# A change to a kernel

A Trainium2 kernel in raw Bass. Each change is traced through the code before it is run; then its result is given, and at the end why.

## The inputs

From the reference program:

~~~python
D_MODEL = 1024
BATCH = 1
SEQ = 512
DEPTH = 2
HEAD_DIM_ATTN = 64
N_HEADS_SB = 8
N_HEADS_DIL = 8
WIDTH_SB = N_HEADS_SB * HEAD_DIM_ATTN
WIDTH_DIL = N_HEADS_DIL * HEAD_DIM_ATTN
ATTN_WIDTH = WIDTH_SB + WIDTH_DIL
DIL_CONFIGS = ((128, 1), (512, 4), (2048, 16))
Q_BLOCK = 128
NUM_BUCKETS = 32
MAX_DISTANCE = 2048
N_HEADS_MLSTM = 8
HEAD_DIM_MLSTM = D_MODEL // N_HEADS_MLSTM
MLSTM_WIDTH = N_HEADS_MLSTM * HEAD_DIM_MLSTM
MLSTM_CHUNK = 128
CONV_WIDTH = 4
FORGET_BIAS_LO = 3.0
FORGET_BIAS_HI = 6.0
D_FF = 2816
N_EVEN = (DEPTH + 1) // 2
N_ODD = DEPTH // 2
EPS = 1e-6
RMS_EPS = 1e-6
LN_EPS = 1e-5
MIX_WIDTH = D_MODEL
POOL_WIDTH = MIX_WIDTH // 2
POOL_WINDOWS = (2, 4, 8, 16)
POOL_GROUPS = len(POOL_WINDOWS)
POOL_GROUP_DIM = POOL_WIDTH // POOL_GROUPS
SSM_WIDTH = MIX_WIDTH - POOL_WIDTH
SSM_GROUP_DIM = 16
SSM_GROUPS = SSM_WIDTH // SSM_GROUP_DIM
SSM_STATE = 64
DT_MIN = 0.001
DT_MAX = 0.1
CONV_CHANNELS = D_MODEL
CONV_KERNEL = 31
N_EVEN_2 = (DEPTH + 1) // 2
def setup_inputs(seed=0):
    out = dict(first_inputs(seed))
    for name, value in second_inputs(seed + 1).items():
        if name != "x":
            out[name + "_2"] = value
    return out
def setup_inputs(seed=0):
    import zlib
    import numpy as np
    out = dict(_drawn_inputs(seed))
    spreads = {}
    factors = {'mlstm_head_g': 21.919,
     'even_norm_2': 3.741,
     'pool_scale_2': 7.115,
     'ssm_log_dt_2': 41.688,
     'ssm_a_re_2': 64.0,
     'ssm_a_im_2': 37.752,
     'ssm_b_re_2': 55.376,
     'ssm_b_im_2': 50.432,
     'ssm_c_re_2': 54.648,
     'ssm_c_im_2': 51.72,
     'odd_norm_2': 4.361,
     'conv_b_2': 22.722,
     'conv_ln_g_2': 18.569,
     'conv_ln_b_2': 51.012}
    for name, (base, spread) in spreads.items():
        noise = np.random.default_rng([zlib.crc32(name.encode()), seed]).standard_normal(out[name].shape)
        drawn = base * np.exp(spread * noise) if base else spread * noise
        out[name] = jnp.asarray(drawn.astype(out[name].dtype))
    for name, factor in factors.items():
        out[name] = (out[name] * factor).astype(out[name].dtype)
    return out
~~~

## The kernel

This version passes the check below. Parts that the changes do not touch are left out, as marked.

~~~python
from contextlib import ExitStack
import numpy as np
import concourse.bass as bass
from concourse import mybir
F32 = mybir.dt.float32
F32R = mybir.dt.float32r
ALU = mybir.AluOpType
ACT = mybir.ActivationFunctionType
AX = mybir.AxisListType
P = 128
T = 512
D = 1024
KD = D // P
# ... lines 14 to 17 left out
RING = 4
SLOT = KD * P
AHEAD = RING - 1
# ... lines 21 to 27 left out
NSTATE_T = 16
STEP = 4
CH = 2 * 16
NCH = T // STEP
TWO_PI = 6.2831845
ROUND = 12582912.0
# ... lines 34 to 54 left out
BLOCKS = _b
SPLIT = {}
# ... lines 57 to 59 left out
    SPLIT[_name] = _c
# ... lines 61 to 82 left out
NVEC = _c
GCOL = {"ffn0.pre": 0, "ffn0.post": 8, "attn.pre": 16, "attn.post": 24, "ffn1.pre": 32, "ffn1.post": 40,
        "ffn2.pre": 48, "ffn2.post": 56, "mlstm.pre": 64, "mlstm.post": 72, "ffn3.pre": 80, "ffn3.post": 88,
        "even.pre": VEC["even_norm"], "odd.pre": VEC["odd_norm"], "final": VEC["final_norm"]}
C_ID, C_TRI, C_ONE, C_INV = 0, P, 2 * P, 3 * P
NCONST = C_INV + 64
def skewed(scratch):
# ... lines 90 to 96 stand in the diff
            return ctx.enter_context(nc.semaphore(name))
        def chunks(ap, n=None):
            return ap.rearrange("p (a n) -> p a n", n=n or T)
        def at(buf, i):
            return buf[:, bass.ds(i, 1), :].rearrange("p a n -> p (a n)")
        base = (nc.sbuf_base + 31) // 32 * 32
        X, XH, XL, HF, MIX = 0, 4096, 8192, 12288, 16384
        RAW = MIX + 24576
        WH = RAW + RING * SLOT
        REST = WH + RING * SLOT
        def place(name, col, cols, dtype=F32):
# ... lines 108 to 111 left out
        xs = place("xs", XH, 8192)
# ... lines 113 to 127 left out
        cst_sb = sb("consts", NCONST)
        vec = sb("vecs", (NVEC + 7) // 8 * 8)[:, 0:NVEC]
# ... lines 130 to 135 left out
        gain = sb("gain", 17 * NSTATE_T)
# ... lines 137 to 145 left out
        inv_d = sb("inv_d", 8)[:, 0:1]
# ... lines 147 to 149 left out
        def unused():
            spare_next[0] += 1
            return spare_cols[:, spare_next[0] - 1:spare_next[0]]
        x_sq, root, rate_post, rate_pre, both = (cols[:, 4 * j:4 * j + 4] for j in range(5))
        diag_post, diag_pre = std, acc
        gauge = chunks(xs[:, :])
# ... lines 156 to 168 left out
        cos_f, sin_f, dec_f = (region(8192 + NSTATE_T * NCH * j, NSTATE_T * NCH) for j in range(3))
        ut_f = region(14336, NSTATE_T * NCH)
        lag_f = [region(16384 + 2048 * q, 2048) for q in range(2)]
# ... lines 172 to 178 left out
        banks = ctx.enter_context(nc.psum_tensor("banks", [P, 8, T], F32))
        lin = [banks[:, i, :] for i in range(4)]
        ps_n = banks[:, 7, :]
        w_loaded = [sem(f"w_loaded{i}") for i in range(RING)]
# ... lines 183 to 212 left out
        xn_ready = sem("xn_ready")
# ... lines 214 to 218 left out
        prep_pe = sem("prep_pe")
        strip_line = sem("strip_line")
        strip_out = sem("strip_out")
# ... lines 222 to 233 stand in the diff
        u_in = sem("u_in")
# ... lines 235 to 241 stand in the diff
        y_made = sem("y_made")
        y_taken = sem("y_taken")
        y_out = sem("y_out")
# ... lines 245 to 279 left out
        e_loaded = sem("e_loaded")
# ... lines 281 to 292 left out
        iota_ready = sem("iota_ready")
# ... lines 294 to 320 left out
        def high_part(act, name, s, k=0):
            if isinstance(k, int) and BLK[name] + k + s + AHEAD >= BLOCKS:
                return
            slot = (s + AHEAD) % RING
            act.wait_ge(w_loaded[slot], 16 * (BLK[name] // RING + (s + AHEAD) // RING + 1) + 4 * k)
            act.activation(wh[:, slot, :], raw[:, slot, :], ACT.Copy).then_inc(w_hi, 1)
        def low_part(pool, name, s, k=0):
            if isinstance(k, int) and BLK[name] + k + s + AHEAD >= BLOCKS:
                return
            slot = (s + AHEAD) % RING
            pool.wait_ge(w_hi, BLK[name] + s + AHEAD + 1 + k)
            pool.tensor_tensor(wl[:, slot, :], raw[:, slot, :], wh_f[:, slot, :],
                               ALU.subtract).then_inc(w_split, 1)
        def first_high(act, b):
            act.wait_ge(w_loaded[b], 16)
            act.activation(wh[:, b, :], raw[:, b, :], ACT.Copy).then_inc(w_hi, 1)
        def first_low(eng, b):
            eng.wait_ge(w_hi, b + 1)
            eng.tensor_tensor(wl[:, b, :], raw[:, b, :], wh_f[:, b, :], ALU.subtract).then_inc(w_split, 1)
# ... lines 340 to 346 left out
        def split_high(act, key, section=None):
            for c in range(KD):
                act.wait_ge(t_ready, TNO[key] + c + 1)
                act.activation(xh[:, c, :], hf[:, c, :], ACT.Copy).then_inc(hi_ready, 1)
                if c == 4 and section:
                    high_part(act, section, 0)
        def split_low(pool, key, section=None):
            for c in range(KD):
                pool.wait_ge(hi_ready, SPLIT[key] + c + 1)
                if c == 3 and key in ("ffn1", "ffn2", "ffn3"):
                    pool.wait_ge(cols_summed, EVENT[key + ".pre"] + 1)
                pool.tensor_tensor(xl[:, c, :], hf[:, c, :], xh_f[:, c, :], ALU.subtract).then_inc(xn_ready, 1)
                if c == 4 and section:
                    low_part(pool, section, 0)
        DT, XR, PHI, R_, EM, SER, MASK, E1, SI, S2, CO, NR, NI, KRE, KIM, DEN, TA, TB = range(0, 288, 16)
        NMX, LSUM, RL = 288, 296, 304
        def col(c, n=16):
            return small[:, c:c + n]
# ... lines 365 to 376 left out
        def strip_scalar(act):
            act.wait_ge(prep_pe, 1)
            act.activation(lines[0:HEADS, :].rearrange("p (a n) -> p a n", a=2),
                           banks[0:HEADS, 4:6, 0:320], ACT.Copy).then_inc(prep_act, 1)
# ... lines 381 to 389 left out
        def rates_scalar(act):
# ... lines 391 to 393 left out
            act.activation(col(SI), col(PHI), ACT.Sin, scale=TWO_PI).then_inc(prep_exp, 1)
            act.activation(col(S2), col(PHI), ACT.Sin, scale=TWO_PI / 2).then_inc(prep_exp, 1)
        chain = [0]
        def link(dve, ins):
            chain[0] += 1
            ins.then_inc(prep, 1)
            dve.wait_ge(prep, chain[0])
        def prep_vector(dve):
# ... lines 402 to 406 left out
            dve.memset(unused(), 0.0).then_inc(h_lo, 2)
            dve.memset(unused(), 0.0).then_inc(h_mul, 2)
        def credits_vector(dve):
            dve.memset(unused(), 0.0).then_inc(conv_act, 2)
            dve.memset(unused(), 0.0).then_inc(tap_sum, 1)
# ... lines 412 to 414 left out
        def rates_vector(dve):
            are, aim = (vec[:, VEC[n]:VEC[n] + 16] for n in ("a_re", "a_im"))
            tt = dve.tensor_tensor
            ts = dve.tensor_scalar
# ... lines 419 to 423 left out
            tt(col(PHI), col(TA), col(TB), ALU.subtract).then_inc(prep_x, 1)
# ... lines 425 to 479 left out
        def two(buf):
            return buf[:, 0:T], buf[:, T:PACKED].rearrange("p (a n) -> p a n", a=2)
        def attention_in_scalar(act):
            for c in range(16):
# ... lines 484 to 486 left out
                act.activation(qkT[:, c, :], lin[c % 4], ACT.Copy,
                               scale=0.125 if c // 4 % 2 == 0 else 1.0).then_inc(tiles_freed, 1)
# ... lines 489 to 505 left out
        def attention_tensor(pe):
# ... lines 507 to 544 left out
            def suffix_sums(u, tiles):
                pe.wait_ge(a_spr, 2 * u + (1 if tiles[0] else 2))
                for kb in tiles:
                    dst = zcols(kb)
# ... lines 549 to 554 left out
            def turn(u, j):
# ... lines 556 to 594 left out
        def attention_scalar(act):
# ... lines 596 to 601 left out
            def logs(u):
                for part in (1, 0):
                    act.wait_ge(a_abs, 2 * u + 2 - part)
                    buf = two(ab[u % 2])[part]
# ... lines 606 to 651 left out
        def attention_vector(dve):
            def spare_sum(u, part):
                dve.wait_ge(a_ln, 2 * u + 2 - part)
                buf = two(sp_[u % 2])[part]
                dve.tensor_tensor(buf, Z23 if part else Z01, buf, ALU.max).then_inc(a_spr, 1)
            def least(u, part):
                dve.wait_ge(a_ex, 2 * u + 2 - part)
                buf = two(ab[u % 2])[part]
# ... lines 660 to 796 left out
        def mlstm_scalar(act):
# ... lines 798 to 826 left out
            for half in range(2):
# ... lines 828 to 832 left out
                for t in range(4):
                    act.activation(mv[:, t, T * half:T * (half + 1)], lin[t], ACT.Copy).then_inc(tiles_freed, 1)
            evac(act, "mlstm.o", 8, lambda i, m: act.activation(at(sigo, 4 * i + m), lin[m], ACT.Sigmoid))
            def decays(u):
                act.wait_ge(m_dm, u + 1)
                act.activation(dm[u % 3], dm[u % 3], ACT.Exp, scale=-1.0).then_inc(m_d, 1)
# ... lines 839 to 843 left out
            def root_of(u):
                act.wait_ge(m_var, u + 1)
                act.activation(var[u % 2], var[u % 2], ACT.Sqrt).then_inc(m_std, 1)
            def high_of(u):
                act.wait_ge(m_fin, u + 1)
                act.activation(xh[:, u, :], fac[u % 2], ACT.Copy).then_inc(m_hh, 1)
# ... lines 850 to 859 left out
        def mlstm_vector(dve):
            tt, ts, stt = dve.tensor_tensor, dve.tensor_scalar, dve.scalar_tensor_tensor
            chain = [0]
            def link(ins):
                chain[0] += 1
                ins.then_inc(g_chain, 1)
                dve.wait_ge(g_chain, chain[0])
            mc = VEC["mconv_w"]
            with dve.Fori(0, 4) as i:
                for m in range(4):
# ... lines 870 to 873 left out
                    ts(c, lin[m], w(3), None, ALU.mult).then_inc(conv_v, 1)
# ... lines 875 to 887 left out
            tt(c_row, i_row, cum, ALU.subtract).then_inc(g_rows, 1)
# ... lines 889 to 892 left out
            ts(e_row, e_row, 3e38, None, ALU.min).then_inc(g_cols, 1)
# ... lines 894 to 960 left out
        def mlstm_pool(pool):
            for name in ("mlstm.qk", "mlstm.v", "mlstm.o"):
                if name == "mlstm.qk":
                    pool.wait_ge(gates_high, 2)
                    pool.tensor_tensor(gates_lo, gates_hi_f, gates_hi_f, ALU.subtract).then_inc(gates_zero, 1)
# ... lines 966 to 975 left out
            for u in range(HEADS + 2):
# ... lines 977 to 983 left out
                if u >= 2:
                    pool.wait_ge(m_hh, u - 1)
                    pool.tensor_tensor(xl[:, u - 2, :], fac[u % 2], xh_f[:, u - 2, :], ALU.subtract).then_inc(m_hid, 1)
        iota_t = wg[:, 0:NCH]
        b_raw = [region(22528 + T * q, T) for q in range(2)]
        c_raw = [region(23552 + T * q, T) for q in range(2)]
        lag_bf = [hf_f[:, 2048 * q:2048 * (q + 1)] for q in range(2)]
# ... lines 991 to 996 left out
        GAIN_B, GAIN_C, DECAY = (0, 4 * NSTATE_T), (8 * NSTATE_T, 12 * NSTATE_T), 16 * NSTATE_T
        def by_tile(buf, n=NCH):
            return buf.rearrange("p (t n) -> p t n", n=n)
        def by_lag(buf):
            return buf.rearrange("p (t k c) -> p t k c", t=NSTATE_T, k=STEP)
        def tile_of(buf, n):
            return buf[:, NCH * n:NCH * (n + 1)]
        def gains_vector(dve):
            tt = dve.tensor_tensor
            made = [0]
            def link(ins):
                made[0] += 1
                ins.then_inc(gain_chain, 1)
                dve.wait_ge(gain_chain, made[0])
            def lag_gain(at_, k):
                return gain[:, at_:at_ + STEP * NSTATE_T].rearrange("p (t k) -> p t k", k=STEP)[:, :, k]
            def times(dst, u, v):
                link(tt(col(TA), u[0], v[0], ALU.mult))
                link(tt(col(TB), u[1], v[1], ALU.mult))
                link(tt(dst[0], col(TA), col(TB), ALU.subtract))
                link(tt(col(TA), u[0], v[1], ALU.mult))
                link(tt(col(TB), u[1], v[0], ALU.mult))
                link(tt(dst[1], col(TA), col(TB), ALU.add))
            power = [tuple(lag_gain(a, k) for a in GAIN_C) for k in range(STEP)]
            into = [tuple(lag_gain(a, s) for a in GAIN_B) for s in range(STEP)]
            link(tt(power[0][0], col(R_), col(CO), ALU.mult))
            link(dve.tensor_copy(power[0][1], col(NI)))
            for k in range(1, STEP):
                times(power[k], power[k - 1], power[0])
            link(dve.tensor_copy(into[STEP - 1][0], col(KRE)))
            link(dve.tensor_copy(into[STEP - 1][1], col(KIM)))
            for k in range(1, STEP):
                times(into[STEP - 1 - k], (col(KRE), col(KIM)), power[k - 1])
# ... lines 1030 to 1071 stand in the diff
                pe.wait_ge(w_split, BLK[name] + m + 1)
                if m >= 4:
                    pe.wait_ge(tiles_freed, FREE0 + TILE[name] + m - 3)
                block_mm(pe, lin[m % 4], m % 4, xh, xl)
            def turn_b(half):
                for q in range(2):
                    for r in range(2):
# ... lines 1079 to 1081 left out
                        for t in range(4):
                            last = pe.transpose(banks[:, 4 + 2 * q + r, NCH * t:NCH * (t + 1)],
                                                tile_of(lag_bf[q], 4 * group + t), ident)
                        last.then_inc(b_turned, 1)
            def drive(b):
                for j in range(4):
                    for q in range(2):
                        last = pe.matmul(banks[:, 4 + 2 * (b % 2) + q, NCH * j:NCH * (j + 1)],
                                         tile_of(lag_f[q], 4 * b + j), tile_of(ut_f, 4 * b + j), start=True, stop=True)
# ... lines 1091 to 1096 stand in the diff
                        pe.matmul(dst[:, 0:CH], b0, c_raw[q][:, CH * n:CH * (n + 1)], start=(q == 0), stop=(q == 1),
                                  skip_group_check=True)
                    for q in range(2):
                        b0 = b_raw[q][:, CH * n:CH * (n + 1)]
                        last = pe.matmul(dst[:, CH:NCH], b0, tile_of(lag_f[q], n)[:, 0:NCH - CH], start=(q == 0),
# ... lines 1102 to 1104 left out
            def outputs(b):
                for j in range(4):
                    n = 4 * b + j
                    dst = banks[:, 4 + b, NCH * j:NCH * (j + 1)]
                    pe.matmul(dst, tile_of(toep_f, n), tile_of(ut_f, n), start=True, stop=False,
                              skip_group_check=True)
                    for q in range(2):
                        last = pe.matmul(dst[:, 1:NCH], tile_of(lag_f[q], n), tile_of(state[q], n)[:, 0:NCH - 1],
                                         start=False, stop=(q == 1), skip_group_check=True)
                last.then_inc(y_made, 1)
# ... lines 1115 to 1121 stand in the diff
            dense(6)
            pe.wait_ge(b_taken, 8)
            pe.wait_ge(u_in, 64)
            drive(0)
            drive(1)
            dense(7)
            dense(8)
            for b in (2, 3):
                pe.wait_ge(s_state, b - 1)
# ... lines 1131 to 1145 stand in the diff
            for g in range(4):
                pe.wait_ge(e_pool, g + 1)
                pe.wait_ge(y_taken, 4)
                if g >= 2:
                    pe.wait_ge(t_ready, TNO["even.y"] + g - 1)
                pe.matmul(banks[:, 4 + g % 2, :], pw[:, P * g:P * (g + 1)], r_pool[g], start=True,
                          stop=True).then_inc(e_pm, 1)
            pe.wait_ge(xn_ready, SPLIT["glu"] + 4)
            pe.wait_ge(tiles_freed, FREE0 + TILE["even.glu"])
            for b in range(4):
                pe.wait_ge(w_split, BLK["even.glu"] + b + 1)
                if b >= 2:
                    pe.wait_ge(tiles_freed, FREE0 + TILE["even.glu"] + 2 * b - 2)
# ... lines 1159 to 1163 left out
        def even_scalar(act):
            for m in range(16):
                if m:
                    high_part(act, "even.in", m % 4, m - m % 4)
                act.wait_ge(blocks_done, BLK["even.in"] + m + 1)
                if m < 4:
                    act.activation(uin[:, m, :].rearrange("p (s c) -> p c s", s=STEP),
                                   lin[m].rearrange("p (c s) -> p c s", s=STEP), ACT.Copy).then_inc(tiles_freed, 1)
                elif m < 8:
                    act.activation(uin[:, m, :], lin[m % 4], ACT.Copy).then_inc(tiles_freed, 1)
                else:
                    act.activation(zin[:, m - 8, :], lin[m % 4], ACT.Silu).then_inc(tiles_freed, 1)
                if m in (4, 5):
                    for g in range(4 * m - 16, 4 * m - 12):
                        half, q, r = g // 4, g // 2 % 2, g % 2
# ... lines 1179 to 1191 stand in the diff
                        act.activation(toep_f[0:CH, T * g:T * (g + 1)], banks[0:CH, 4 + g, :],
                                       ACT.Copy).then_inc(k_taken, 1)
                    act.wait_ge(k_taken, 4)
# ... lines 1195 to 1208 stand in the diff
                act.activation(y_hi[:, c, :], uin[:, c, :], ACT.Copy).then_inc(hi_ready, 1)
            for b in range(4):
                high_part(act, "even.glu", b)
                if b >= 2:
                    act.wait_ge(tiles_freed, FREE0 + TILE["even.glu"] + 2 * b - 2)
                act.wait_ge(blocks_done, BLK["even.glu"] + b + 1)
                act.activation(sig_e[b % 2], lin[2 * (b % 2) + 1], ACT.Sigmoid).then_inc(e_sig, 1)
            split_high(act, "even.y")
            squares_between(act, 0, "even.out")
        def squares_between(act, n, section):
            act.activation(unused(), inv_d, ACT.Sqrt)
# ... lines 1220 to 1232 left out
        def add_square(dve, name, c):
            dve.wait_ge(x_squared, 8 * {"ffn0.pre": 0, "odd.pre": 1, "final": 2}[name] + c + 1)
            if c > 1:
                dve.wait_ge(acc_ready, ADDED[name] + c - 1)
            buf = gauge0 if name == "ffn0.pre" else hf
            dve.tensor_tensor(acc[:, :], buf[:, 0, :] if c == 1 else acc[:, :], buf[:, c, :],
# ... lines 1239 to 1251 stand in the diff
                cols = slice(T * b, T * (b + 1))
                co, si, decay = cos_f[:, cols], sin_f[:, cols], dec_f[:, cols]
                n = 13 * b
                dve.wait_ge(s_in, b + 1)
# ... lines 1256 to 1258 left out
                if b:
                    dve.wait_ge(s_state, b)
# ... lines 1261 to 1267 left out
                tt(bi, bi, q2, ALU.subtract).then_inc(s_step, 1)
# ... lines 1269 to 1278 left out
                dve.wait_ge(s_step, n + 10)
                tt(bi, bi, co, ALU.mult).then_inc(s_step, 1)
                dve.wait_ge(s_step, n + 11)
# ... lines 1282 to 1288 stand in the diff
            for g, w in enumerate((2, 4, 8, 16)):
                u_g = uin[:, 4 + g, :]
                src, k = u_g, 1
                while k < w:
                    dst = win[steps % 2]
                    dve.tensor_copy(dst[:, 0:k], src[:, 0:k])
                    tt(dst[:, k:T], src[:, k:T], src[:, 0:T - k], ALU.add).then_inc(e_win, 1)
                    steps += 1
                    dve.wait_ge(e_win, steps)
                    src, k = dst, 2 * k
                o = C_INV + 16 * g
                tt(src[:, 0:16], src[:, 0:16], cst_sb[:, o:o + 16], ALU.mult).then_inc(e_w2, 1)
                stt(u_g[:, 16:T], src[:, 16:T], 1.0 / w, u_g[:, 16:T], ALU.mult, ALU.subtract)
                dve.wait_ge(e_w2, g + 1)
                tt(u_g[:, 0:16], src[:, 0:16], u_g[:, 0:16], ALU.subtract).then_inc(e_pool, 1)
# ... lines 1304 to 1313 left out
            for b in range(4):
                dve.wait_ge(e_sig, b + 1)
                tt(hf[:, 4 + b, :].rearrange("p (c s) -> p c s", s=STEP),
                   lin[2 * (b % 2)].rearrange("p (s c) -> p c s", s=STEP),
                   sig_e[b % 2].rearrange("p (s c) -> p c s", s=STEP), ALU.mult).then_inc(tiles_freed, 2)
                dve.wait_ge(tiles_freed, FREE0 + TILE["even.glu"] + 2 * b + 2)
                tt(hf[:, 4 + b, :], hf[:, 4 + b, :], zin[:, 4 + b, :], ALU.mult).then_inc(t_ready, 1)
            residual(dve, "even.out", "odd.pre")
        def even_load(pool):
            for dst, src in ((b_raw[0], bst[0]), (b_raw[1], bst[1]), (c_raw[0], cst[0]), (c_raw[1], cst[1])):
                pool.dma_start(dst, src).then_inc(e_loaded, 16)
            pool.iota(iota_t, [[STEP, NCH]], base=0, channel_multiplier=0,
                      allow_small_or_imprecise_dtypes=True).then_inc(iota_ready, 1)
        def even_pool(pool):
# ... lines 1328 to 1330 left out
            pool.tensor_copy(by_tile(dec_f), gain[:, DECAY:DECAY + NSTATE_T].unsqueeze(2)
                             .to_broadcast([P, NSTATE_T, NCH])).then_inc(decay_set, 1)
            pool.wait_ge(decay_set, 1)
            pool.memset(by_tile(dec_f)[:, :, 0:1], 0.0).then_inc(decay_set, 1)
# ... lines 1335 to 1337 left out
            for c in range(4):
                pool.wait_ge(hi_ready, SPLIT["glu"] + c + 1)
                pool.tensor_tensor(y_lo[:, c, :], uin[:, c, :], y_hi_f[:, c, :], ALU.subtract).then_inc(xn_ready, 1)
# ... lines 1341 to 1343 left out
        def turn_u(sp):
            for b in range(4):
                sp.wait_ge(tiles_freed, FREE0 + TILE["even.in"] + b + 1)
                sp.dma_start(turn[0, P * b:P * (b + 1), :], uin[:, b, :]).then_inc(u_out, 16)
            sp.wait_ge(u_out, 64)
# ... lines 1349 to 1368 left out
        def odd_scalar(act):
            act.wait_ge(o_v, 1)
            def gate_and_taps(i):
                for s in range(2):
# ... lines 1373 to 1381 left out
                    for j in range(POOL_TAPS):
# ... lines 1383 to 1385 left out
                        act.activation(taps[j], g, ACT.Copy, scale=w).then_inc(tap_prod, 1)
# ... lines 1387 to 1404 left out
        def odd_vector(dve):
            ts, tt, stt = dve.tensor_scalar, dve.tensor_tensor, dve.scalar_tensor_tensor
# ... lines 1407 to 1430 left out
            ts(mean, banks[:, 6, :], 1.0 / D, None, ALU.mult).then_inc(o_cen, 1)
            dve.wait_ge(o_cen, 1)
            for c in range(KD):
                tt(cc[:, c, :], cc[:, c, :], mean, ALU.subtract).then_inc(o_cen, 1)
# ... lines 1435 to 1442 left out
        def take_std(act, name):
            act.wait_ge(sumsq_ready, 1)
            act.activation(std[:, :], ps_n, ACT.Sqrt, bias=eps[:, 1:2], scale=1.0 / D).then_inc(std_ready, 1)
# ... lines 1446 to 1449 left out
        def sumsq_of(pe, signal, base, buf=sq):
            for c in range(KD):
                pe.wait_ge(signal, base + c + 1)
# ... lines 1453 to 1469 left out
        def branch_tensor(pe, name):
            p = POSTS.index(name)
            buf = gauge if name.startswith("ffn") else gauge_mix
# ... lines 1473 to 1476 left out
            col_sum(pe, sums[0], buf[:, S0[1], :], False, True).then_inc(cols_summed, 1)
# ... lines 1478 to 1483 left out
            col_sum(pe, sums[2], buf[:, SP[1], :], False, True).then_inc(cols_summed, 1)
# ... lines 1485 to 1493 left out
        def root_scalar(act, event, src):
            act.activation(root, src, ACT.Sqrt, bias=eps[:, 0:1]).then_inc(root_ready, 1)
# ... lines 1496 to 1506 left out
        def block_mm(pe, dst, q, hi, lo, n=KD, k0=0, total=KD):
# ... lines 1508 to 1513 left out
        def _(sp):
            sp.dma_start(vec[:, :], vecs).then_inc(in_loaded, 16)
# ... lines 1516 to 1518 left out
            for c in range(KD):
                sp.dma_start(x[:, c, :], x_in[:, c, :]).then_inc(x_loaded[c], 16)
                if c < 3:
                    load(0, c)
            sp.dma_start(cst_sb[:, :], consts[:, 0:NCONST]).then_inc(consts_loaded, 16)
            load(0, 3)
            def loads(lo, hi):
                if hi // RING > lo // RING:
                    with sp.Fori(lo // RING, hi // RING) as i:
                        for s in range(RING):
                            sp.wait_ge(blocks_done, 4 * i + s - 3)
                            load(i, s)
            def some(blocks):
                for b in blocks:
# ... lines 1533 to 1543 stand in the diff
            sp.wait_ge(out_done, 16 * KD)
        @block.tensor
        def _(pe):
            def first_three(name, key):
                pe.wait_ge(tiles_freed, FREE0 + TILE[name])
                for k in range(KD):
                    if key.startswith("ffn"):
                        pe.wait_ge(x_high, KD * int(key[3:]) + k + 1)
                    else:
                        pe.wait_ge(hi_ready, SPLIT[key] + k + 1)
# ... lines 1554 to 1559 left out
                    pe.wait_ge(xn_ready, SPLIT[key] + k + 1)
# ... lines 1561 to 1654 left out
        def _(act):
            def branch_out(name):
# ... lines 1657 to 1659 left out
                buf = gauge if per > 1 else gauge_mix
# ... lines 1661 to 1663 left out
                for m in range(KD):
# ... lines 1665 to 1671 left out
                    g = g_of(name + ".post", m)
                    act.activation(buf[:, S0[m % 2], :], lin[m % 4], ACT.Square).then_inc(branch_sq, 1)
                    act.activation(buf[:, SG[m % 2], :], lin[m % 4], ACT.Square, scale=g).then_inc(branch_sq, 1)
                    if last:
# ... lines 1676 to 1681 stand in the diff
                    root_scalar(act, EVENT[name + ".post"] + 1, x_sq)
            def split_x(name):
                event = EVENT[name + ".pre"]
                for c in range(KD):
# ... lines 1686 to 1694 left out
                    act.activation(xh[:, c, :], x[:, c, :], ACT.Copy, scale=g).then_inc(x_high, 1)
                    act.activation(hf[:, c, :], x[:, c, :], ACT.Copy, scale=g).then_inc(hi_ready, 1)
# ... lines 1697 to 1703 left out
            def ffn(name, idx):
# ... lines 1705 to 1708 left out
                def hidden_high(i, s):
                    act.wait_ge(h_mul, KF * idx + 2 * i + s + 3)
                    act.activation(at(hh, 2 * i + s), ht[:, s, :], ACT.Copy).then_inc(h_hi, 1)
# ... lines 1712 to 1738 left out
            act.dma_start(bk[0:LB, :], buckets).then_inc(strip_line, 16)
            act.dma_start(rb[0:NB_BUCKETS, :], rel_bias).then_inc(strip_line, 16)
            act.dma_start(wg[:, :], w_gates).then_inc(gates_loaded, 16)
            act.dma_start(pw[:, :], pool_w).then_inc(gates_loaded, 16)
            act.dma_start(gain[:, 0:P], consts[:, NCONST:NCONST + P]).then_inc(mask_loaded, 16)
# ... lines 1744 to 1751 left out
            split_x("ffn2")
            ffn("ffn2", 2)
            split_high(act, "mlstm", "mlstm.qk")
            mlstm_scalar(act)
# ... lines 1756 to 1761 stand in the diff
            root_scalar(act, EVENT["odd.pre"], sums[0])
            split_high(act, "odd", "odd.in")
            odd_scalar(act)
# ... lines 1765 to 1767 left out
        def _(dve):
# ... lines 1769 to 1774 left out
            def post(name):
# ... lines 1776 to 1779 left out
                buf = gauge if ffn_ else gauge_mix
                nxt = FOLLOWS[name]
                event = EVENT[name + ".post"]
                for m in range(KD):
# ... lines 1784 to 1788 left out
                    dve.scalar_tensor_tensor(buf[:, SP[m % 2], :], lin[m % 4], g_of(name + ".post", m), x[:, m, :],
                                             ALU.mult, ALU.mult).then_inc(tiles_freed, 1)
                    if 1 <= m < KD - 1:
                        dve.wait_ge(tiles_freed, FREE0 + TILE[section] + m + 1)
                        for w, slots in enumerate((S0, SG, SP)):
                            if m > 1:
                                dve.wait_ge(acc_ready, ADDED[name] + 3 * (m - 2) + w + 1)
# ... lines 1796 to 1801 stand in the diff
                def add(c):
                    dve.wait_ge(scaled, scale_x + c + 1)
                    dve.tensor_tensor(x[:, c, :], x[:, c, :], hf[:, c, :], ALU.add).then_inc(x_ready, 1)
# ... lines 1805 to 1896 left out
        def _(pool):
            def ffn(name, idx):
                gu = name + ".gu"
                def hidden_low(i, s):
                    pool.wait_ge(h_hi, KF * idx + 2 * i + s + 1)
                    pool.sem_inc(pool_turn, 1)
                    pool.tensor_tensor(at(hl, 2 * i + s), ht[:, s, :], at(hh_f, 2 * i + s),
                                       ALU.subtract).then_inc(h_lo, 1)
# ... lines 1905 to 1921 left out
            pool.dma_start(strip, skewed(scratch)).then_inc(strip_in, 16)
# ... lines 1923 to 1985 left out
def kernel(**inputs):
# ... lines 1987 to 2016 left out
    w_gates = w[:, 4096:].reshape(KD, P, 16).transpose(1, 0, 2).reshape(P, 128)
# ... lines 2018 to 2035 left out
    vecs = np.zeros((P, NVEC), np.float32)
# ... lines 2037 to 2048 left out
    def diagonal(v):
# ... lines 2050 to 2053 left out
        return out.reshape(NSTATE_T, P, 32).transpose(1, 0, 2).reshape(P, 512)
    bst = np.stack([diagonal(a["ssm_b_re_2"][0]), diagonal(a["ssm_b_im_2"][0])])
    cst = np.stack([diagonal(a["ssm_c_re_2"][0].transpose(0, 2, 1)),
                    diagonal(a["ssm_c_im_2"][0].transpose(0, 2, 1))])
    arrays = {
        "x_in": a["x"].reshape(T, KD, P).transpose(2, 1, 0), "weights": w8, "vecs": vecs,
        "consts": constants(), "rel_bias": a["rel_bias"], "buckets": bias_columns(), "w_gates": w_gates,
        "pool_w": a["pool_w_2"][0].transpose(1, 0, 2).reshape(P, 512), "bst": bst, "cst": cst,
    }
    arrays = {k: np.ascontiguousarray(v) for k, v in arrays.items()}
    nc = _bacc.Bacc("TRN2", target_bir_lowering=False, num_devices=1)
# ... lines 2065 to 2071 stand in the diff
~~~

## The check

Each version is built for the chip and then run in the instruction-level simulator with its race detector on. The run must end, and the outputs must be finite and agree with the reference within bounds. A version can fail by a data race, a semaphore race, a deadlock, NaN or inf, wrong values, a read of memory that it has not written, or a refusal by the build. The simulator fills memory that was never written with NaN and refuses most reads of bytes that still belong to an earlier tile.

## Change 1, to the kernel above

~~~diff
--- before.py
+++ after.py
@@ -90,7 +90,7 @@
     w = HEADS * STRIP_W
     return bass.AP(tensor=scratch.tensor, offset=scratch.offset + w + P - 1,
                    ap=[[w - 1, P], [STRIP_W, HEADS], [1, T]])
-def build(nc, x_in, weights, vecs, consts, rel_bias, buckets, w_gates, pool_w, bst, cst, scratch, turn, out):
+def build(nc, x_in, weights, vecs, consts, rel_bias, buckets, w_gates, pool_w, bst, cst, scratch, turn, park, out):
     ctx = ExitStack()
     with ctx:
         def sem(name):
@@ -222,12 +222,15 @@
         strip_in = sem("strip_in")
         out_done = sem("out_done")
         pool_turn = sem("pool_turn")
-        tab = sem("tab")
-        tab_sin = sem("tab_sin")
+        piece_step = sem("piece_step")
+        piece_made = sem("piece_made")
+        piece_sin = sem("piece_sin")
+        piece_out = [sem(f"piece_out{i}") for i in range(3)]
+        tables_in = sem("tables_in")
+        lag_b_in = sem("lag_b_in")
+        lag_c_in = sem("lag_c_in")
         decay_set = sem("decay_set")
         gain_chain = sem("gain_chain")
-        lag_b = sem("lag_b")
-        b_kept = sem("b_kept")
         b_turned = sem("b_turned")
         b_taken = sem("b_taken")
         u_out = sem("u_out")
@@ -235,7 +238,6 @@
         s_in = sem("s_in")
         s_step = sem("s_step")
         s_state = sem("s_state")
-        lag_c = sem("lag_c")
         k_made = sem("k_made")
         k_taken = sem("k_taken")
         k_moved = sem("k_moved")
@@ -1030,42 +1032,86 @@
             link(tt(gain[:, DECAY:DECAY + NSTATE_T], col(R_), col(R_), ALU.mult))
             link(tt(gain[:, DECAY:DECAY + NSTATE_T], gain[:, DECAY:DECAY + NSTATE_T],
                     gain[:, DECAY:DECAY + NSTATE_T], ALU.mult))
-        def lagged_vector(dve, signal, dst, gains, src, tmp, second, n=0):
+        def piece_pair(i):
+            return [gauge[:, 2 * (i % 3) + q, :] for q in range(2)]
+        steps_made = [0]
+        def piece_link(dve, ins):
+            steps_made[0] += 1
+            ins.then_inc(piece_step, 1)
+            dve.wait_ge(piece_step, steps_made[0])
+        def piece_vector(dve, i):
+            kind, b = i // 4, i % 4
+            ts, tt = dve.tensor_scalar, dve.tensor_tensor
+            one, two = piece_pair(i)
+            tmp = gauge[:, 6, :]
+            if i == 0:
+                dve.wait_ge(iota_ready, 1)
+                dve.wait_ge(e_loaded, 64)
+            if i >= 3:
+                dve.wait_ge(piece_out[i % 3], 16 * (i // 3))
+            if kind == 0:
+                shape = [P, 4, NCH]
+                piece_link(dve, tt(by_tile(one), iota_t.unsqueeze(1).to_broadcast(shape),
+                                   col(PHI)[:, 4 * b:4 * b + 4].unsqueeze(2).to_broadcast(shape), ALU.mult))
+                piece_link(dve, ts(two, one, ROUND, ROUND, ALU.add, ALU.subtract))
+                piece_link(dve, tt(one, one, two, ALU.subtract))
+                piece_link(dve, ts(two, one, 0.25, None, ALU.is_gt))
+                dve.scalar_tensor_tensor(two, one, 0.25, two, ALU.add, ALU.subtract).then_inc(piece_made, 1)
+                return
+            gains, src = ((GAIN_B, b_raw), (GAIN_C, c_raw))[kind - 1]
+            dve.wait_ge(piece_made, i)
+            if i == 8:
+                piece_link(dve, ts(c_raw[1], c_raw[1], -1.0, None, ALU.mult))
+            shape = [P, 4, STEP, CH]
+            part = slice(4 * CH * b, 4 * CH * (b + 1))
             def g(which):
-                a = gains[which]
-                return (gain[:, a:a + STEP * NSTATE_T].rearrange("p (t k) -> p t k", k=STEP).unsqueeze(3)
-                        .to_broadcast([P, NSTATE_T, STEP, CH]))
+                a = gains[which] + 4 * STEP * b
+                return gain[:, a:a + 4 * STEP].rearrange("p (t k) -> p t k", k=STEP).unsqueeze(3).to_broadcast(shape)
             def v(which):
-                return (src[which].rearrange("p (t c) -> p t c", c=CH).unsqueeze(2)
-                        .to_broadcast([P, NSTATE_T, STEP, CH]))
-            tt = dve.tensor_tensor
-            tt(by_lag(dst[0]), g(0), v(0), ALU.mult).then_inc(signal, 1)
-            tt(by_lag(tmp[0]), g(1), v(1), ALU.mult).then_inc(signal, 1)
-            tt(by_lag(dst[1]), g(0), v(1), ALU.mult).then_inc(signal, 1)
-            dve.wait_ge(signal, n + 2)
-            tt(dst[0], dst[0], tmp[0], ALU.subtract if second == ALU.add else ALU.add).then_inc(signal, 1)
-            dve.wait_ge(signal, n + 4)
-            tt(by_lag(tmp[1]), g(1), v(0), ALU.mult).then_inc(signal, 1)
-            dve.wait_ge(signal, n + 5)
-            tt(dst[1], dst[1], tmp[1], second).then_inc(signal, 1)
-        def tables_vector(dve):
-            ts, tt = dve.tensor_scalar, dve.tensor_tensor
-            dve.wait_ge(iota_ready, 1)
-            shape = [P, NSTATE_T, NCH]
-            tt(by_tile(sin_f), iota_t.unsqueeze(1).to_broadcast(shape), col(PHI).unsqueeze(2).to_broadcast(shape),
-               ALU.mult).then_inc(tab, 1)
-            dve.wait_ge(tab, 1)
-            ts(cos_f, sin_f, ROUND, ROUND, ALU.add, ALU.subtract).then_inc(tab, 1)
-            dve.wait_ge(tab, 2)
-            tt(sin_f, sin_f, cos_f, ALU.subtract).then_inc(tab, 1)
-            dve.wait_ge(tab, 3)
-            ts(cos_f, sin_f, 0.25, None, ALU.is_gt).then_inc(tab, 1)
-            dve.wait_ge(tab, 4)
-            dve.scalar_tensor_tensor(cos_f, sin_f, 0.25, cos_f, ALU.add, ALU.subtract).then_inc(tab, 1)
-        def tables_scalar(act):
-            act.wait_ge(tab, 5)
-            act.activation(sin_f, sin_f, ACT.Sin, scale=TWO_PI)
-            act.activation(cos_f, cos_f, ACT.Sin, scale=TWO_PI).then_inc(tab_sin, 1)
+                return src[which][:, part].rearrange("p (t c) -> p t c", c=CH).unsqueeze(2).to_broadcast(shape)
+            def lagged(buf):
+                return buf.rearrange("p (t k c) -> p t k c", t=4, k=STEP)
+            first, second = (ALU.subtract, ALU.add) if kind == 1 else (ALU.add, ALU.subtract)
+            tt(lagged(one), g(0), v(0), ALU.mult).then_inc(piece_step, 1)
+            steps_made[0] += 1
+            piece_link(dve, tt(lagged(tmp), g(1), v(1), ALU.mult))
+            piece_link(dve, tt(one, one, tmp, first))
+            tt(lagged(two), g(0), v(1), ALU.mult).then_inc(piece_step, 1)
+            steps_made[0] += 1
+            piece_link(dve, tt(lagged(tmp), g(1), v(0), ALU.mult))
+            made = tt(two, two, tmp, second)
+            if kind == 1:
+                piece_link(dve, made)
+                for q, buf in enumerate((one, two)):
+                    last = dve.tensor_copy(src[q][:, part].rearrange("p (t c) -> p t c", c=CH),
+                                           lagged(buf)[:, :, STEP - 1, :])
+                made = last
+            made.then_inc(piece_made, 1)
+        def piece_scalar(act, i):
+            one, two = piece_pair(i)
+            act.wait_ge(piece_made, i + 1)
+            if i < 4:
+                act.activation(one, one, ACT.Sin, scale=TWO_PI)
+                act.activation(two, two, ACT.Sin, scale=TWO_PI).then_inc(piece_sin, 1)
+                act.wait_ge(piece_sin, i + 1)
+            c = 2 * (i % 3)
+            act.dma_start(park[i], xs[:, T * c:T * (c + 2)]).then_inc(piece_out[i % 3], 16)
+        def parked_piece(sp, kind, q, dst, signal):
+            sp.dma_start(dst.rearrange("p (b n) -> p b n", n=T),
+                         park[4 * kind:4 * kind + 4, :, T * q:T * (q + 1)].rearrange("b p n -> p b n")
+                         ).then_inc(signal, 16)
+        def tables_back(sp):
+            for slot in range(3):
+                sp.wait_ge(piece_out[slot], 64)
+            for q, dst in enumerate((sin_f, cos_f)):
+                parked_piece(sp, 0, q, dst, tables_in)
+            sp.wait_ge(xn_ready, SPLIT["even"] + KD)
+            for q in range(2):
+                parked_piece(sp, 1, q, lag_bf[q], lag_b_in)
+        def lag_c_back(sp):
+            sp.wait_ge(s_in, 4)
+            for q in range(2):
+                parked_piece(sp, 2, q, lag_f[q], lag_c_in)
         def even_in_tensor(pe, first_three):
             name = "even.in"
             def dense(m):
@@ -1091,6 +1137,8 @@
                 last.then_inc(s_in, 1)
             def kernels():
                 for n in range(NSTATE_T):
+                    if n % 8 == 0:
+                        pe.wait_ge(s_state, 3 + n // 8)
                     dst = banks[0:CH, 4 + n // 4, NCH * (n % 4):NCH * (n % 4 + 1)]
                     for q in range(2):
                         b0 = b_raw[q][:, CH * n:CH * (n + 1)]
@@ -1115,7 +1163,7 @@
             first_three(name, "even")
             for m in (3, 4):
                 dense(m)
-            pe.wait_ge(lag_b, 6)
+            pe.wait_ge(lag_b_in, 32)
             turn_b(0)
             dense(5)
             turn_b(1)
@@ -1131,15 +1179,15 @@
                 drive(b)
                 dense(7 + b)
             dense(11)
-            pe.wait_ge(lag_c, 7)
-            pe.wait_ge(b_kept, 1)
+            pe.wait_ge(lag_c_in, 32)
+            pe.wait_ge(piece_made, 12)
             kernels()
             dense(12)
-            dense(13)
             pe.wait_ge(k_taken, 4)
             pe.wait_ge(k_moved, 48)
             for b in range(4):
                 outputs(b)
+            dense(13)
             dense(14)
             dense(15)
         def even_tensor(pe):
@@ -1179,13 +1227,6 @@
                         act.wait_ge(b_turned, g + 1)
                         act.activation(lag_f[q][:, T * (2 * half + r):T * (2 * half + r + 1)],
                                        banks[:, 4 + 2 * q + r, :], ACT.Copy).then_inc(b_taken, 1)
-                if m == 5:
-                    for q in range(2):
-                        last = act.activation(b_raw[q].rearrange("p (t c) -> p t c", c=CH),
-                                              by_lag(lag_bf[q])[:, :, STEP - 1, :], ACT.Copy)
-                    last.then_inc(b_kept, 1)
-                if m == 6:
-                    tables_scalar(act)
                 if m == 11:
                     for g in range(4):
                         act.wait_ge(k_made, g + 1)
@@ -1195,14 +1236,13 @@
                     for s in range(1, STEP):
                         act.dma_start(by_tile(toep_f)[CH * s:CH * (s + 1), :, CH * s:NCH],
                                       by_tile(toep_f)[0:CH, :, 0:NCH - CH * s]).then_inc(k_moved, 16)
-                if m == 13:
+                if m == 12:
                     for b in range(4):
                         act.wait_ge(y_made, b + 1)
                         act.activation(ut_f[:, T * b:T * (b + 1)], banks[:, 4 + b, :], ACT.Copy).then_inc(y_taken, 1)
-                    for b in range(4):
                         act.wait_ge(y_taken, b + 1)
                         act.dma_start(turn[1, P * b:P * (b + 1), :], ut_f[:, T * b:T * (b + 1)]).then_inc(y_out, 16)
-                if m == 14:
+                if m == 13:
                     turn_y(act)
             for c in range(4):
                 act.wait_ge(t_ready, TNO["glu"] + c + 1)
@@ -1239,13 +1279,7 @@
                               ALU.add).then_inc(acc_ready, 1)
         def even_vector(dve):
             ts, tt, stt = dve.tensor_scalar, dve.tensor_tensor, dve.scalar_tensor_tensor
-            dve.wait_ge(e_loaded, 64)
-            dve.wait_ge(xn_ready, SPLIT["even"] + 8)
-            lagged_vector(dve, lag_b, lag_bf, GAIN_B, b_raw, (sin_f, cos_f), ALU.add)
-            dve.wait_ge(lag_b, 6)
-            tables_vector(dve)
-            ts(c_raw[1], c_raw[1], -1.0, None, ALU.mult).then_inc(lag_c, 1)
-            dve.wait_ge(tab_sin, 1)
+            dve.wait_ge(tables_in, 32)
             dve.wait_ge(decay_set, 2)
             for b in range(4):
                 br, bi = (banks[:, 4 + 2 * (b % 2) + q, :] for q in range(2))
@@ -1282,7 +1316,6 @@
                 tt(state[0][:, cols], br, q1, ALU.subtract).then_inc(s_step, 1)
                 dve.wait_ge(s_step, n + 12)
                 tt(state[1][:, cols], bi, q2, ALU.add).then_inc(s_state, 1)
-            lagged_vector(dve, lag_c, lag_f, GAIN_C, c_raw, (dec_f, dec_f), ALU.subtract, 1)
             steps = 0
             dve.wait_ge(s_state, 4)
             dve.wait_ge(tiles_freed, FREE0 + TILE["even.in"] + 8)
@@ -1533,11 +1566,15 @@
                     sp.wait_ge(blocks_done, b - 3)
                     load(b // RING, b % RING)
             first = BLK["even.in"]
-            loads(RING, first + 8)
+            loads(RING, first + 4)
+            tables_back(sp)
+            loads(first + 4, first + 8)
             some(range(first + 8, first + 9))
             turn_u(sp)
-            some(range(first + 9, first + 12))
-            loads(first + 12, BLOCKS)
+            some(range(first + 9, first + 14))
+            lag_c_back(sp)
+            some(range(first + 14, first + 16))
+            loads(first + 16, BLOCKS)
             for c in range(KD):
                 sp.wait_ge(t_ready, TNO["final"] + c + 1)
                 sp.dma_start(out[:, c, :], hf[:, c, :]).then_inc(out_done, 16)
@@ -1676,6 +1713,11 @@
                         act.wait_ge(cols_summed, EVENT[name + ".post"] + 1)
                         root_scalar(act, EVENT[name + ".post"], sums[0])
                     act.activation(hf[:, m, :], lin[m % 4], ACT.Copy, scale=g).then_inc(branch_sq, 1)
+                    if name == "ffn3" and 1 <= m < 7:
+                        piece_scalar(act, 2 * m - 2)
+                        piece_scalar(act, 2 * m - 1)
+                        if m == 2:
+                            act.activation(unused(), inv_d, ACT.Sqrt)
                 high_part(act, section, 3, per * KD - 4)
                 if not FOLLOWS[name].startswith("ffn"):
                     act.wait_ge(fresh_ready, p + 2)
@@ -1756,6 +1798,8 @@
             branch_out("mlstm")
             split_x("ffn3")
             ffn("ffn3", 3)
+            for slot in range(3):
+                act.wait_ge(piece_out[slot], 64)
             split_high(act, "even", "even.in")
             even_scalar(act)
             act.wait_ge(cols_summed, EVENT["odd.pre"] + 1)
@@ -1796,6 +1840,9 @@
                             total = buf[:, TOTAL[w], :]
                             dve.tensor_tensor(total, buf[:, slots[0], :] if m == 1 else total, buf[:, slots[m % 2], :],
                                               ALU.add).then_inc(acc_ready, 1)
+                    if name == "ffn3" and m < 6:
+                        piece_vector(dve, 2 * m)
+                        piece_vector(dve, 2 * m + 1)
                 scale_x = 8 * p
                 def move(c):
                     dve.tensor_tensor(hf[:, c, :], hf[:, c, :], banks[:, 7, :], ALU.mult).then_inc(scaled, 1)
@@ -2065,7 +2112,8 @@
     args = [nc.dram_tensor(k, v.shape, F32, kind="ExternalInput").ap() for k, v in arrays.items()]
     scratch = nc.dram_tensor("scratch", (P + 1, HEADS * STRIP_W), F32, kind="Internal").ap()
     turn = nc.dram_tensor("turn", (2, T, T), F32, kind="Internal").ap()
+    park_ = nc.dram_tensor("park", (12, P, 2 * T), F32, kind="Internal").ap()
     out = nc.dram_tensor("out", (P, KD, T), F32, kind="ExternalOutput").ap()
-    build(nc, *args, scratch, turn, out)
+    build(nc, *args, scratch, turn, park_, out)
     r = _run(nc, [arrays], core_ids=[0])
     return r.results[0]["out"].transpose(2, 1, 0).reshape(1, T, D)
~~~

### Trace

1. Hunks in order.
- `build` gains `park`.
- Semaphores: `tab`, `tab_sin`, `lag_b`, `b_kept`, `lag_c` go. `piece_step`, `piece_made`, `piece_sin`, `piece_out[3]`, `tables_in`, `lag_b_in`, `lag_c_in` come.
- `lagged_vector`, `tables_vector`, `tables_scalar` become 12 pieces in `gauge` slots 0..6, parked in DRAM and read back by SP.
- `kernels()` waits on `s_state`, banks 4..7.
- PE waits `lag_b_in`, `lag_c_in`, `piece_made`; `outputs` moves ahead of `dense(13)`.
- ACT loses the `b_kept` copy and the tables; the output evacuation moves to m=12, `turn_y` to m=13.
- DVE waits `tables_in` and loses both lag computations.
- SP block loads are regrouped around `tables_back` and `lag_c_back`.
- `branch_out` and `post` of ffn3 call the pieces; ACT waits `piece_out` before the even split.
- A DRAM tensor (12, 128, 1024) is added.

2. Can DVE and ACT block each other? DVE at m=0 makes pieces 0,1; at m=1 pieces 2,3; at m=5 pieces 10,11. ACT at m=1 takes 0,1; at m=6 takes 10,11. Piece 3 waits `piece_out[0] >= 16`, piece 0's store, issued by ACT at m=1 after `piece_made >= 1`, already met at DVE m=0. Piece 7 (DVE m=3) waits slot 1 at 32, piece 4's store, issued by ACT at m=3 needing `piece_made >= 5`, met at DVE m=2. Piece 11 waits slot 2 at 48, piece 8's store, ACT m=5. DVE's column sums for m stand before its pieces, and ACT's three outputs for m stand before `piece_scalar`. No cycle shows.

3. Is `piece_out` ambiguous? Pieces i and i+3 share one, but piece i+3 is written only after the full earlier count, and its store only after `piece_made`. Two stores never overlap on one semaphore, which answers the Trainium skill's warning (DMA: Bandwidth & Descriptors) about two in-flight DMAs sharing a count. Each slot ends at 4*16 = 64, the value waited for.

4. Chains in a piece. Kind 0: each op is linked, the last increments `piece_made`, and the next piece uses other slots. Kinds 1 and 2: the first product raises `piece_step` unwaited, the next link waits for both; likewise for `two`. `tmp` is rewritten only after the linked read of it. Across pieces `dve.wait_ge(piece_made, i)` covers the last read of `tmp`. The copies into `b_raw[:, part]` follow the linked reads of that part, and DVE is strict FIFO; the second copy carries the increment. For i<4 ACT waits `piece_sin` before the store; the first Sin precedes the counted one on a FIFO engine.

5. Arithmetic. B has `first` subtract, `second` add; C has add and subtract, as the old `second` gave. `c_raw[1]` is negated at i=8, before any C piece and before `kernels()`, as formerly. Gains start at `gains[which] + 16*b`, i.e. 4 tiles by 4 lags; source columns are 128*b..128*b+127; 4*4*32 = 512 = T. `park[4*kind+b]` has `one` in columns 0..511, and readback puts q=0 in `sin_f`, q=1 in `cos_f`. Old `sin_f` held the plain fraction and `cos_f` the shifted one: same assignment.

6. Inputs of the early pieces: `e_loaded 64` and `iota_ready` are waited at i=0. Does the pool issue `even_load` early enough? If it stood after the pool's ffn3 work, DVE would wait on it while that work waited on ACT. The call site is left out. `b_raw` begins at region column 22528 and `c_raw` ends at 24576; two 22-chunk hidden buffers would fill 22*512*2 = 22528, so these addresses fit a load before ffn3 ends, if KF is 22 (2816/128). The place of `gains_vector` is also left out. Neither is shown wrong.

7. Does `gauge[0..6]` collide with the branch sums? `xs` has 8192/512 = 16 slots; the sums name two each of S0, SG, SP and three TOTAL, nine, and 7+9 = 16. Their values are left out. DVE's first piece follows a down-projection tile, so PE has finished the gate/up blocks that read `xh` and `xl`. Matmuls complete in order. ACT waits all `piece_out` at 64 before `split_high` rewrites `xh`.

8. Is `tables_back` writing hidden values still in use? `sin_f` and `cos_f` lie at 8192..12287. `loads(RING, first + 4)` ends with block first+3, whose wait is `blocks_done >= first`: every ffn3 block has finished. The alignment of `first` to RING sits in omitted lines; the Fori form already relied on it. Closed by that wait. The `lag_bf` readback into `hf` waits `xn_ready` at `SPLIT["even"] + KD`, the old guard.

9. `turn_b` writes banks 4..7 after `lag_b_in 32`. That count follows the full even split, hence `t_ready` for all `hf` chunks and the earlier DVE use of bank 7. PSUM is ordered there.

10. SP order. Block first+13 waits `blocks_done >= first+10`, so dense(9). Then `s_in 4` needs drive(3), which stands before dense(10) and needs only `s_state 2`. ACT at m=11 first needs block 14; SP issues it after `lag_c_back`, with `blocks_done >= first+11`, dense(10). At m=12 block 15 needs dense(11). At m=13 block 16 needs dense(12). PE issues 10, 11, then waits for `lag_c_in`; no cycle. Loaded blocks 9..13, 14..15 and 16 onward leave no gap. `lag_f` is overwritten only after all drives have read it.

11. `kernels()` banks: n=0..7 use banks 4,5, last read by the scan b=2, `s_state 3`. n=8..15 use banks 6,7, scan b=3, `s_state 4`. `s_state` rises on the last op of each scan, after a wait for the previous one. Could `toep_f` writes meet scan 3? ACT writes columns T*g for g=0,1 possibly during it. Its address is left out; 20480..22527 is the gap between `lag_f` and `b_raw`, and nothing printed shows an alias.

12. Moved outputs. ACT m=11 drains the kernels and issues `k_moved`; PE does dense(12), waits 4 and 48, runs `outputs`, then dense(13). ACT m=12 evacuates block 12 before `y_made`, so neither waits for the other. Output b reads `ut_f` group b, and ACT overwrites only that group after `y_made b+1`. The state reads are covered by `s_state 4`.

13. Removed waits: DVE's `e_loaded` moved to piece 0; `b_kept` is replaced by `piece_made 12`; `lag_c`'s coverage by `s_state` and `lag_c_in`. DVE reads the tables after two full DMA counts, 32. One extra `unused()` column and four net semaphores are small; the totals are left out.

14. The riskiest access is SP's write of the tables over the hidden buffers, closed by `blocks_done >= first` in `loads(RING, first + 4)`. Next is the bank reuse in `kernels()`, closed by `pe.wait_ge(s_state, 3 + n // 8)`. The remaining risk lies in omitted lines: the sum slots, `even_load`'s place, `spare_cols`. The printed lines show no fault, so a pass is expected.

Verdict before the run: it passes the check (chance of passing: 82 in 100).

### Result

The version passed the check. It also gave the right result on a Trainium2 chip.

## Why change 1 passed

A near version failed with a data race:

~~~text
PsumBankConflict: PSUM bank conflict (core 0): PE WRITE(banks) and the earlier DVE READ(banks) both use PSUM bank 4, partitions 0-31, and nothing orders them: the earlier instruction is DVE instruction #1271 and engine PE is only synchronized with DVE instructions through #1258.
Prior Instruction I-10904 : DVE TensorTensor wait:S[s_step]>=37 out=[dt.float32@hf_sb_53_set+1024:[[4096, 128], [1, 512]]] in=[dt.float32@banks_set+2048:[[4096, 128], [1, 512]], dt.float32@rstd_sb_62_set:[[512, 128], [1, 512]]] op=AluOpType.subtract  update:S[s_step]++1
[cut]
~~~

From that version to this one:

~~~diff
--- before.py
+++ after.py
@@ -1138,4 +1138,6 @@
             def kernels():
                 for n in range(NSTATE_T):
+                    if n % 8 == 0:
+                        pe.wait_ge(s_state, 3 + n // 8)
                     dst = banks[0:CH, 4 + n // 4, NCH * (n % 4):NCH * (n % 4 + 1)]
                     for q in range(2):
@@ -1185,5 +1187,4 @@
             pe.wait_ge(k_moved, 48)
             for b in range(4):
-                pe.wait_ge(s_state, b + 1)
                 outputs(b)
             dense(13)
~~~

The easiest place to break was the loss of `pe.wait_ge(lag_c, 7)`. DVE brought `lag_c` from 1 to 7 only after its four scans, so that wait also kept `kernels()` off the PSUM banks the scans were reading.

Its replacements do not. `lag_c_in` depends on `sp.wait_ge(s_in, 4)`, which PE raises in `drive(3)`. `piece_made` reaches 12 during ffn3. Before `kernels()`, PE's last scan wait is `pe.wait_ge(s_state, b - 1)` with b=3, which is 2.

The new line `pe.wait_ge(s_state, 3 + n // 8)`, under `n % 8 == 0`, restores the order. At n=0 it waits for 3 before banks 4 and 5, and at n=8 for 4 before banks 6 and 7. These are the banks of scans b=2 and b=3. Each scan raises `s_state` on its last operation.

The near version waited for these two scans only before `outputs(b)`, after `kernels()`. Its message names a DVE subtract after `s_step>=37`, that is n=26 plus 11 in scan b=2. It reads `banks` at 2048, bank 4, and writes at +1024, group 2 of `state[0]`. The PE instruction is not named. It is likely the first matmul of `kernels()`, whose `banks[0:CH` covers partitions 0-31.

The deciding rule is in the message: accesses by two engines to one bank and partitions must be ordered. The Trainium skill's PSUM page says the same per bank and quadrant.

The trace in hindsight. Step 11 decided it: n=0..7 on banks 4 and 5 after `s_state 3`, n=8..15 on banks 6 and 7 after `s_state 4`; the near version's message confirms that risk. Step 14 ranked this bank reuse second, behind the table readback closed by `blocks_done >= first`.

Recounting holds: net four semaphores (nine added, five removed), slot totals of 64, block 14 first needed at m=11.

Steps 6, 7 and 11 rested on left-out lines: the places of `even_load` and `gains_vector`, the sum slots in `gauge`, and the address of `toep_f`. The simulator pass shows no fault there in this build; the separate chip run gave the right result.

To carry over. When a change moves work off an engine and drops the semaphore that work raised, list everything the old wait ordered, PSUM bank reads included, and check that the new waits come after the same reads.
